# A change to a kernel

A Trainium2 kernel in Tile. Each change is traced through the code before it is run; then its result is given, and at the end why.

## The inputs

From the reference program:

~~~python
D_MODEL = 1024
BATCH = 1
SEQ = 256
DEPTH = 1
HEAD_DIM = 64
N_HEADS_A = 8
N_KV_A = 2
GQA_GROUP = N_HEADS_A // N_KV_A
N_HEADS_B = 8
WIDTH_A = N_HEADS_A * HEAD_DIM
WIDTH_B = N_HEADS_B * HEAD_DIM
KV_WIDTH_A = N_KV_A * HEAD_DIM
IN_WIDTH = WIDTH_A + 2 * KV_WIDTH_A + 3 * WIDTH_B
D_FF = 2816
CONV_WIDTH = 3
GRID_W = 64
ROPE_THETA = 10000.0
ROPE_AXIS_DIM = HEAD_DIM // 2
Q_BLOCK = 128
DIL_BLOCK = 64
DILATED_PATTERNS = ((128, 1), (512, 4), (2048, 16))
NORM_EPS = 1e-6
NEG_INF = -1e30
DEPTH_2 = 2
CTX_LEN = 256
ATT_HEADS = 8
ATT_HEAD_DIM = 64
ATT_QK_DIM = ATT_HEADS * 2 * ATT_HEAD_DIM
ATT_V_DIM = ATT_HEADS * 2 * ATT_HEAD_DIM
ROPE_BASE = 10000.0
ROPE_PAIRS = ATT_HEAD_DIM // 4
SSD_D_INNER = 2 * D_MODEL
SSD_HEAD_DIM = 64
SSD_HEADS = SSD_D_INNER // SSD_HEAD_DIM
SSD_GROUPS = 8
SSD_STATE = 128
SSD_CONV = 5
SSD_CHUNK = 128
SSD_CONV_DIM = SSD_D_INNER + 2 * SSD_GROUPS * SSD_STATE
D_FF_2 = 4 * D_MODEL
N_BRANCH = 2
N_MOD = 6
_drawn_inputs = setup_inputs
def setup_inputs(seed=0):
    out = dict(first_inputs(seed))
    for name, value in second_inputs(seed + 1).items():
        if name != "x":
            out[name + "_2"] = value
    return out
def setup_inputs(seed=0):
    import zlib
    import numpy as np
    out = dict(_drawn_inputs(seed))
    spreads = {}
    factors = {'conv_b': 4.52,
     'norm_mix_g_2': 4.553,
     'conv_b_2': 8.0,
     'ssd_d_2': 8.0,
     'ssd_norm_g_2': 7.683,
     'lambda_q1_2': 4.79,
     'lambda_k1_2': 8.0,
     'lambda_q2_2': 8.0,
     'lambda_k2_2': 8.0,
     'attn_subln_g_2': 8.0}
    for name, (base, spread) in spreads.items():
        noise = np.random.default_rng([zlib.crc32(name.encode()), seed]).standard_normal(out[name].shape)
        drawn = base * np.exp(spread * noise) if base else spread * noise
        out[name] = __import__('jax').numpy.asarray(drawn.astype(out[name].dtype))
    for name, factor in factors.items():
        out[name] = (out[name] * factor).astype(out[name].dtype)
    return out
~~~

## The kernel

This version passes the check below. Parts that the changes do not touch are left out, as marked.

~~~python
import math
from contextlib import ExitStack
from itertools import islice
import numpy as np
import concourse.bacc as bacc
import concourse.bass as bass
import concourse.tile as tile
from concourse import mybir
from concourse.bass_utils import run_bass_kernel_spmd
F32 = mybir.dt.float32
F32R = mybir.dt.float32r
I32 = mybir.dt.int32
# ... lines 13 to 18 left out
P = 128
# ... lines 20 to 51 left out
ROPE1 = np.arange(64).reshape(2, 2, 16).transpose(1, 0, 2).reshape(-1)
SOON = 250
CUTS = [slice(a, b) for a, b in ((0, 2), (2, 4), (4, 6), (6, 8))]
NWARM = 12
NEED_ROWS = 3
B1_STEP = [7] * 12 + [2.8] * 6
# ... lines 58 to 65 stand in the diff
    ([("ga", 0), ("ga", 1), ("ga", 2), ("ga", 3), ("gs", 0)],
     [[("ao", 0)], [("ao", 1)], [("ao", 2)], [("ao", 3)], [("gs", 1)], [], [("gs", 2)], [("gs", 3)]]),
)
class Stream:
    def __init__(self, gen, carry=False):
        self.gen, self.credit, self.carry = gen, 0, carry
    def run(self, columns):
        self.credit = columns + (self.credit if self.carry else 0)
        while self.credit > 0:
            n = next(self.gen, None)
            if n is None:
                break
            self.credit -= n
class Build:
# ... lines 80 to 82 left out
    def pool(self, name, bufs=1, space=None, reuse=None, side=None):
        kw = {} if side is None else {"side": side}
        if space is not None:
# ... lines 86 to 91 left out
        raw = self.wraw.tile([P, 8, 256], F32, tag="raw", name="raw")
# ... lines 93 to 112 left out
        raw = self.wraw.tile([P, 8, 256], F32, tag="raw", name="raw")
        nc.sync.dma_start(raw, src)
        hi = pool.tile([P, 8, 256], F32R, tag="whB", name="whB", bufs=bufs)
# ... lines 116 to 129 left out
    def mm2_g(self, outs, w, x, tok, k0=0, start=True, stop=True):
        kw = dict(skip_group_check=True)
        for k in range(8):
            xh, xl = x[0](k0 + k, tok), x[1](k0 + k, tok)
            for m in range(2):
                whi, wlo = w[m]
                self.mmul(outs[m], whi[:, k, :], xh, stop=False,
                          start=start and k == 0 and (m == 0 or outs[0].tensor is not outs[1].tensor), **kw)
# ... lines 138 to 140 left out
    def mm2(self, *args, **kw):
        for _ in self.mm2_g(*args, **kw):
            pass
    def mmA(self, *args, **kw):
        for _ in self.mmA_g(*args, **kw):
            pass
    def mmH_g(self, out, w, m, x, segs, **kw):
        for t in segs:
            yield from self.mmA_g(out[:, t], w, m, x, t, **kw)
    def mmH(self, *args, **kw):
        for _ in self.mmH_g(*args, **kw):
# ... lines 152 to 162 left out
    def mmB(self, *args, **kw):
        for _ in self.mmB_g(*args, **kw):
# ... lines 165 to 169 left out
    def soon(self):
        return self.tc.high_priority(offset=SOON)
# ... lines 172 to 180 left out
        for _ in range(3):
# ... lines 182 to 199 left out
        ps = self.psA.tile([P, 512], F32, tag="A", name="psw")
        for _ in range(n):
            self.mmul(ps[:, :P], self.one1, self.one1, start=True, stop=True)
    def rstd(self, accs, n, dim, pool, between=None, root=True):
# ... lines 204 to 230 left out
        pr = self.psC.tile([P, 512], F32, tag="C", name="psr")
# ... lines 232 to 251 left out
        self.wraw = es.enter_context(self.pool("wraw", 3))
        self.hp = es.enter_context(self.pool("hp"))
        self.dr = es.enter_context(self.pool("dr", space=DRAM))
        self.mm = es.enter_context(self.pool("mm", 3, space=PSUM))
        self.psA = es.enter_context(self.pool("psA", 2, space=PSUM))
        self.psB = es.enter_context(self.pool("psB", 1, space=PSUM))
        self.psC = es.enter_context(self.pool("psC", 1, space=PSUM))
        self.psD = es.enter_context(self.pool("psD", 1, space=PSUM))
# ... lines 260 to 292 left out
        for _ in self.ada_g(l, j, pool, (self.psD, "D")):
# ... lines 294 to 297 left out
        raw = pool.tile([P, 8, 256], F32, tag="araw", name="araw", bufs=2)
        self.nc.sync.dma_start(raw, self.a["ada"][l, i])
        return raw
    def ada_g(self, l, j, pool, psum, pend=None, raws=()):
        nc = self.nc
        raws = list(raws)
        ps = psum[0].tile([P, 512], F32, tag=psum[1], name="psada")
        for i in range(2):
            raw = raws.pop(0) if raws else self.ada_load1(l, 2 * j + i, pool)
            for kk in range(2):
                for q in range(4):
                    self.mmul(ps[32 * q:32 * q + 32, i * 256:(i + 1) * 256], self.cs[:, 2 * q + kk, :],
                                     raw[:, 2 * q + kk, :], start=kk == 0, stop=kk == 1,
                                     skip_group_check=True)
                yield 1024
        sb = pool.tile([P, 512], F32, tag="adasb", name="adasb")
        nc.scalar.copy(sb, ps)
        def later():
            pt = psum[0].tile([P, 512], F32, tag=psum[1], name="psadat")
            for i in range(4):
                self.transpose(pt[:, i * 128:(i + 1) * 128], sb[:, i * 128:(i + 1) * 128])
            m = self.mod[l][:, 4 * j:4 * j + 4, :]
            nc.vector.tensor_reduce(
                out=m, in_=pt.rearrange("p (t q r) -> p t r q", t=4, q=4)[:, :, 0:2, :], axis=AX.X, op=ADD)
            nc.vector.tensor_tensor(out=m, in0=m, in1=blast(self.vec(f"adab{l}", 4 * j, 4), 2), op=ADD)
        if pend is None:
            later()
        else:
            pend.append(later)
    def modcoef(self, l, which, g, col):
        nc = self.nc
        t = self.cp.tile([P, 8], F32, tag=f"A{which}{col}", name="Acoef")
# ... lines 330 to 332 left out
    def block1(self, xl, xc):
        nc, a = self.nc, self.a
        S = 256
        tk = slice(0, S)
        self.pin = True
        with ExitStack() as es:
            wk = es.enter_context(self.pool("b1", reuse="tile", side="right"))
            wf = es.enter_context(self.pool("wf", side="right"))
            ea = es.enter_context(ExitStack())
            wa = ea.enter_context(self.pool("b1a", reuse="tile"))
# ... lines 343 to 345 left out
            raw = self.wraw.tile([P, 8, 256], F32, tag="raw", name="raw")
            wkv = [wf.tile([P, 8, 256], F32R, tag=n, name=n, bufs=2) for n in ("whB", "wlB")]
# ... lines 348 to 350 left out
            acc = wa.tile([P, S], F32, name="sqa")
            pw = self.psC.tile([P, 512], F32, tag="C", name="psw")
            for _ in range(NWARM):
                self.mmul(pw[:, :P], self.one1, self.one1, start=True, stop=True)
            pskv = self.mm.tile([P, 512], F32, tag="mm", name="pskv")
            with self.tc.manual_schedule(engines={ENG.DVE, ENG.Activation}):
                for ks in CUTS:
# ... lines 358 to 363 left out
                    for t in range(2):
                        for _ in self.mmB_g(pskv[:, t * 256:(t + 1) * 256], wkv, hx, slice(t * 128, (t + 1) * 128),
                                            range(ks.start, ks.stop), t == 0):
                            pass
                for k in range(8):
                    if k == 0:
                        nc.scalar.activation(out=acc, in_=xl[:, k, :], func=AF.Square)
                    else:
                        sq = wa.tile([P, S], F32, tag="sq", name="sq", bufs=4)
# ... lines 373 to 376 left out
            rp = wa.tile([P, 256], F32, name="rp")
# ... lines 378 to 380 left out
            for nm, g in (("q", "qag"), ("k", "kag")):
                gc = wa.tile([P, 2, 64], F32, name="gc" + nm)
                gs = wa.tile([P, 2, 64], F32, name="gs" + nm)
# ... lines 384 to 391 left out
            qT = {nm: wa.tile([P, n, S], F32, name="T" + nm) for nm, n in (("qa", 4), ("qb", 4))}
            kT = {"ka": [wa.tile([P, 2, S], F32, name=f"Tka{i}") for i in range(2)], "kb": [xc[:, 4 * i:4 * i + 4, :] for i in range(2)]}
# ... lines 394 to 397 left out
            vA = wa.tile([P, 2, 128], F32, name="vA")
            vB = wa.tile([P, 2, 512], F32, name="vB")
            sq8 = wa.tile([P, 2, 8], F32, name="sq8")
            pend = []
            def flush():
                while pend:
                    pend.pop(0)()
# ... lines 405 to 409 left out
            def hstat(ps, n):
                sq = wa.tile([P, 2, 4, 64], F32, tag="hsq", name="hsq", bufs=2)[:, :, :n]
                nc.scalar.activation(out=sq, in_=ps, func=AF.Square)
                ms = wa.tile([P, 2, n], F32, tag=f"hms{n}", name="hms", bufs=2)
                nc.vector.tensor_reduce(out=ms, in_=sq, axis=AX.X, op=ADD)
                nc.vector.scalar_tensor_tensor(out=ms, in0=ms, scalar=1.0 / 64, in1=blast(rve, n), op0=MUL, op1=ADD)
                return self.rsqrt(ms.rearrange("p t h -> p (t h)"), wa, 2 * n, tag=f"hn{n}").rearrange("p (t h) -> p t h", t=2)
            def rope(ps, n, tab):
                gc, gs = tab
                y = wa.tile([P, 2, 4, 64], F32, tag="hy", name="hy", bufs=2)[:, :, :n]
                nc.vector.tensor_tensor(out=y, in0=ps, in1=b4(gc, n), op=MUL)
                y2 = wa.tile([P, 2, 4, 64], F32, tag="hy2", name="hy2")[:, :, :n]
                for x in range(2):
                    nc.vector.tensor_tensor(out=y2[:, :, :, 32 * x:32 * x + 32], in0=ps[:, :, :, 32 - 32 * x:64 - 32 * x],
                                            in1=b4(gs[:, :, 32 * x:32 * x + 32], n), op=MUL)
                nc.vector.tensor_tensor(out=y, in0=y, in1=y2, op=ADD)
                return y
            def products(ci):
                w = self.wloadB(a["w_in"][ci], wf, 2) if ci != 7 else w1
# ... lines 429 to 435 stand in the diff
            def turn4(y, dsts, scale=None):
                pt = self.mm.tile([P, 512], F32, tag="mm", name="ptq")
                for i in range(2):
                    for t in range(2):
                        self.transpose(pt[:, i * 256 + t * 128:i * 256 + t * 128 + 128], y[:, t, i * 128:(i + 1) * 128])
                p3 = pt.rearrange("p (i t) -> p i t", i=2)
                for rows, dst in dsts:
                    if scale is None:
# ... lines 444 to 447 left out
            def qk_g(ci, nm, q):
                ps = yield from products(ci)
                ps = ps.rearrange("p (t h d) -> p t h d", t=2, h=4)
                with self.soon():
                    y = qk_norm(ps, nm, q)
                def later():
                    js = slice(2 * q, 2 * q + 2)
                    dsts = [(slice(0, P), qT[nm][:, js, :])] if nm in qT else [(hrow[i], kT[nm][i][:, js, :]) for i in range(2)]
                    with self.soon():
                        turn4(y.rearrange("p t h d -> p t (h d)"), dsts, None if nm == "qa" else self.v1(nm + "c"))
                    ready.add((nm, q))
                pend.append(later)
            def qk_norm(ps, nm, q):
# ... lines 461 to 464 left out
                else:
                    if nm == "qb":
                        nc.vector.tensor_scalar(out=rs, in0=rs, scalar1=0.125, scalar2=None, op0=MUL)
                    y = wa.tile([P, 2, 4, 64], F32, tag="hy", name="hy", bufs=2)
                    nc.vector.tensor_tensor(out=y, in0=ps, in1=h64(rs), op=MUL)
                return y
            def v_g(ci, q):
                ps = yield from products(ci)
# ... lines 473 to 475 left out
                ready.add(("vb", q))
            def kv():
                p3 = pskv.rearrange("p (t c) -> p t c", t=2)
                for t in range(2):
                    nc.scalar.activation(out=vA[:, t, :], in_=p3[:, t, 128:], func=AF.Identity, scale=rt[:, t:t + 1])
# ... lines 481 to 487 stand in the diff
            mix = {"a": [wk.tile([P, 4, S], F32R, name="m" + n) for n in ("hi", "lo")]}
            sm, o, ss = {}, {}, {}
            for grp in "ab":
                sm[grp] = wk.tile([P, 2, 8], F32, name="sm" + grp)
                o[grp] = wk.tile([P, 2, 8, 64], F32, tag="o", name="o" + grp, bufs=2)
                ss[grp] = wk.tile([P, 2, 2], F32, name="ss" + grp)
            po = {}
            def scores(grp, h):
                j, i = h // 2, h % 2
                q_, k_ = (qT["qa"][:, j, :], kT["ka"][i][:, h // 4, :]) if grp == "a" else (qT["qb"][:, j, :], kT["kb"][i][:, j, :])
                ps = self.psA.tile([P, 512], F32, tag="A", name="pss")
                s3 = ps.rearrange("p (t k) -> p t k", t=2)
                for t in range(2):
                    self.mmul(s3[:, t, :], q_[:, t * 128:(t + 1) * 128], k_, start=True, stop=True)
                pr = wa.tile([P, 2, 256], F32, tag="pr", name="pr", bufs=3)
                mx = wa.tile([P, 2], F32, tag="mx", name="mx", bufs=3)
                if grp == "a":
                    nc.vector.tensor_reduce(out=mx, in_=s3, axis=AX.X, op=MAX, negate=True)
                    nc.vector.tensor_tensor(out=mx, in0=mx, in1=sq8[:, :, h], op=MUL)
                    src, sc = s3, [sq8[:, t, h:h + 1] for t in range(2)]
                else:
                    bt = wa.tile([P, 2, 256], F32, tag="bt", name="bt", bufs=2)
                    nc.sync.dma_start(bt, a["alibi"][h])
                    nc.vector.tensor_tensor(out=pr, in0=s3, in1=bt, op=ADD)
                    nc.vector.tensor_reduce(out=mx, in_=pr, axis=AX.X, op=MAX, negate=True)
                    src, sc = pr, [1.0, 1.0]
                for t in range(2):
                    nc.scalar.activation(out=pr[:, t, :], in_=src[:, t, :], func=AF.Exp, scale=sc[t],
                                         bias=mx[:, t:t + 1], accum_out=sm[grp][:, t, h:h + 1])
                return pr
            def turn(pr):
                pt = self.psB.tile([P, 512], F32, tag="B", name="ptp")
                for kt in range(2):
                    for t in range(2):
                        self.transpose(pt[:, kt * 256 + t * 128:kt * 256 + t * 128 + 128], pr[:, t, kt * 128:(kt + 1) * 128])
                pT = wa.tile([P, 2, 256], F32, tag="pT", name="pT", bufs=2)
                nc.scalar.copy(pT, pt.rearrange("p (a b) -> p a b", a=2))
                return pT
            def weigh(grp, h, pT):
                q, hh = h // 4, h % 4
                if hh == 0:
                    po[grp, q] = (self.psC if q == 0 else self.psD).tile([P, 512], F32, tag="CD"[q], name="po")
                ps = po[grp, q]
                for t in range(2):
                    for kt in range(2):
                        v = vA[:, kt, q * 64:(q + 1) * 64] if grp == "a" else vB[:, kt, h * 64:(h + 1) * 64]
                        self.mmul(ps[:, t * 256 + hh * 64:t * 256 + hh * 64 + 64], pT[:, kt, t * 128:(t + 1) * 128], v,
                                  start=kt == 0, stop=kt == 1, skip_group_check=True)
                if hh == 3:
                    hs = slice(4 * q, 4 * q + 4)
                    s = sm[grp][:, :, hs]
                    nc.vector.reciprocal(out=s, in_=s)
                    nc.vector.tensor_tensor(out=o[grp][:, :, hs], in0=ps.rearrange("p (t h d) -> p t h d", t=2, h=4), in1=h64(s), op=MUL)
                    for t in range(2):
                        junk = wk.tile([P, 256], F32, tag="junk", name="junk")
                        nc.scalar.activation(out=junk, in_=o[grp][:, t, hs].rearrange("p h d -> p (h d)"), func=AF.Square,
                                             accum_out=ss[grp][:, t, q:q + 1])
                if h == 7:
                    v = wk.tile([P, 2], F32, name="mv" + grp)
                    nc.vector.tensor_tensor(out=v, in0=ss[grp][:, :, 0], in1=ss[grp][:, :, 1], op=ADD)
                    nc.vector.tensor_scalar(out=v, in0=v, scalar1=1.0 / 512, scalar2=EPS, op0=MUL, op1=ADD)
                    r = self.rsqrt(v, wk, 2, tag="mr" + grp)
                    og = wk.tile([P, 512], F32, tag="og", name="og")
                    nc.sync.dma_start(og, a["oab"]["ab".index(grp)])
                    for t in range(2):
                        v = o[grp][:, t].rearrange("p h d -> p (h d)")
                        nc.vector.scalar_tensor_tensor(out=v, in0=v, scalar=r[:, t:t + 1], in1=og, op0=MUL, op1=MUL)
            def mixed(grp, parts=range(2)):
                if grp == "b":
# ... lines 557 to 563 stand in the diff
                                           o[grp][:, t].rearrange("p h d -> p (h d)")[:, (2 * i + m) * 128:(2 * i + m + 1) * 128])
                    ins = self.split(mhi[:, 2 * i:2 * i + 2], mlo[:, 2 * i:2 * i + 2], pt.rearrange("p (m t) -> p m t", m=2))
                return ins
            wo, pso = {}, {}
            def wout_g(c, half):
                if half == 0:
                    w = self.wloadB(a["w_out"][c], wf, 2)
                    wo[c] = [[v[:, :, m * 128:(m + 1) * 128] for v in w] for m in range(2)]
                    pso[c] = self.mm.tile([P, 512], F32, tag="mm", name="psx")
                for m in range(2):
                    for k in range(4 * half, 4 * half + 4):
                        whi, wlo = wo[c][m]
                        out = pso[c][:, m * 256:(m + 1) * 256]
                        xh, xl_ = [v[:, k - 4 * half, :S] for v in mix["ab"[half]]]
                        self.mmul(out, whi[:, k, :], xh, start=k == 0 and m == 0, stop=False, skip_group_check=True)
                        self.mmul(out, whi[:, k, :], xl_, start=False, stop=False, skip_group_check=True)
                        self.mmul(out, wlo[:, k, :], xh, start=False, stop=k == 7, skip_group_check=True)
                        yield 768
            def stream():
                ad = (n for j in range(NADA) for n in self.ada_g(0, j, wk, (self.mm, "mm"), pend))
                yield from v_g(7, 0)
                yield from qk_g(0, "qa", 0)
                for job in ((qk_g, 1, "qa", 1), (qk_g, 3, "qb", 0), (qk_g, 5, "kb", 0), (qk_g, 4, "qb", 1), (qk_g, 6, "kb", 1), (v_g, 8, 1)):
                    yield from job[0](*job[1:])
                    yield from islice(ad, 2)
                yield from islice(ad, 2)
                flush()
                for c in range(2):
                    yield from wout_g(c, 0)
                yield from ad
                flush()
            bg = Stream(stream(), True)
            bg.run(13 * 768)
            pn = self.psC.tile([P, 512], F32, tag="C", name="pst")
            for t in range(2):
                self.mmul(pn[:, t:t + 1], acc[:, t * 128:(t + 1) * 128], self.one1[:, :1], start=True, stop=True,
                          skip_group_check=True)
            rv = wa.tile([P, 2], F32, name="rv")
            nc.vector.tensor_scalar(out=rv, in0=pn[:, :2], scalar1=1.0 / 1024, scalar2=EPS, op0=MUL, op1=ADD)
            rve = wa.tile([P, 2], F32, name="rve")
            nc.vector.tensor_scalar(out=rve, in0=rv, scalar1=EPS, scalar2=None, op0=MUL)
            with self.soon():
                rt = self.rsqrt(rv, wa, 2, tag="rt")
                kv()
            self.ada_start(wk)
            units = [(g, h) for g in "ab" for h in range(8)]
            need = {("a", 0): [("qa", 0)], ("a", 4): [("qa", 1)], ("b", 0): [("qb", 0), ("kb", 0)], ("b", 4): [("qb", 1), ("kb", 1)]}
            n, prs, pts = len(units), {}, {}
            for i in range(n + 2):
                step = B1_STEP[i] * 256
                if i < n:
                    while not all(v in ready for v in need.get(units[i], [])):
                        bg.run(256)
                    if units[i] in need:
                        bg.credit = 0
                        bg.run(NEED_ROWS * 768)
                        bg.credit = 0
                    with self.soon():
                        prs[i] = scores(*units[i])
                bg.run(step)
                if i > 1:
                    grp, h = units[i - 2]
                    while grp == "b" and ("vb", h // 4) not in ready:
                        bg.run(256)
                    with self.soon():
                        weigh(grp, h, pts.pop(i - 2))
                bg.run(step)
# ... lines 631 to 642 stand in the diff
            with self.soon():
                ins = mixed("b")
            with self.tc.issue_after(ins):
                w2 = self.wload(a["w_out"][2])
            mx = [lambda k, t, i=i: mix["ab"[k // 4]][i][:, k % 4, t] for i in range(2)]
            ew = self.es.enter_context(ExitStack())
            wq = ew.enter_context(self.pool("sq2", reuse="tile"))
            sq_ = wq.tile([P, 2, S], F32, name="sqs")
            for c in range(4):
                if c < 2:
                    for _ in wout_g(c, 1):
# ... lines 654 to 659 left out
                else:
                    ps = self.mm.tile([P, 512], F32, tag="mm", name="psx")
                    for m in range(2):
                        if c == 3 and m == 1:
                            ps1 = self.mm.tile([P, 512], F32, tag="mm", name="psx")
# ... lines 665 to 690 left out
            pu = [self.mm.tile([P, 512], F32, tag="mm", name="psu") for _ in range(2)]
# ... lines 692 to 701 left out
        with ExitStack() as es:
# ... lines 703 to 717 left out
            pend = []
            ghi = wk.tile([P, 22, S], F32R, name="ghi")
            glo = wk.tile([P, 22, S], F32R, name="glo")
            for m in range(22):
                ys = []
                if m > 1:
                    w = self.wload(a["w_up"][m], after=after if m == 3 else ())
                    ps = self.mm.tile([P, 512], F32, tag="mm", name="psu")
                    us = [ps[:, i * 256:(i + 1) * 256] for i in range(2)]
                    if m == 2:
                        self.mm2(us, w, hx, tk)
                    else:
                        for i in range(2):
                            self.mmA(us[i], w, i, hx, tk)
                else:
                    us = [wk.tile([P, S], F32, tag=f"cy{i}", name="cu", bufs=4) for i in range(2)]
                    with self.tc.issue_after(after[1]):
                        for i in range(2):
                            nc.vector.tensor_tensor(out=us[i], in0=pu[m][:, i * 256:(i + 1) * 256], in1=rs, op=MUL)
                for i, u in enumerate(us):
                    ci = 2 * m + i
                    y = wk.tile([P, S], F32, tag=f"cy{i}", name="cy", bufs=4)
                    nc.scalar.activation(out=y, in_=u, func=AF.Identity, scale=self.v1("cw", 44 + ci, 1),
                                         bias=self.v1("cb", ci, 1))
                    nc.vector.scalar_tensor_tensor(out=y[:, 1:], in0=u[:, :S - 1], scalar=self.v1("cw", ci, 1),
                                                   in1=y[:, 1:], op0=MUL, op1=ADD)
                    nc.vector.scalar_tensor_tensor(out=y[:, :S - 1], in0=u[:, 1:], scalar=self.v1("cw", 88 + ci, 1),
# ... lines 745 to 749 left out
                while pend:
                    pend.pop()()
                if m in ADA_UP:
                    for _ in self.ada_g(0, NADA + ADA_UP.index(m), wk, (self.psD, "D"), pend):
# ... lines 754 to 758 left out
            accs, A = [], self.modcoef(0, 1, self.vec("nmix0"), 0)
            xa = wk.tile([P, 8, 256], F32, tag="araw", name="xa", bufs=2)
            for c in range(4):
                ps = [self.mm.tile([P, 512], F32, tag="mm", name=f"psd{m}") for m in range(2)]
                for k0, nk in ((0, 8), (8, 8), (16, 6)):
                    w = self.wload(a["w_down"][c, :, k0:k0 + nk, :], nk=nk)
                    for m in range(2):
                        self.mmA(ps[m][:, :S], w, m, gx, tk, nk=nk, k0=k0, start=k0 == 0, stop=k0 == 16)
                for m in range(2):
                    nc.vector.tensor_tensor(out=xl[:, 2 * c + m, :], in0=ps[m][:, :S], in1=xl[:, 2 * c + m, :], op=ADD)
                self.settle(xl[:, 2 * c:2 * c + 2, :], c, accs, lambda c: wk.tile([P, 512], F32, tag="sq" + "0113"[c], name="sqx"), xa, A)
# ... lines 770 to 776 stand in the diff
                    ad = self.ada_g(0, 11, wk, (self.psD, "D"))
                    self.run_g(ad, 2)
            first = self.lead(0, h0, accs, xa, [ad], wd)
        return h0, first
    def modulated(self, wk, x, t0, A, B, hi, lo):
        nc = self.nc
# ... lines 783 to 785 left out
        for k in range(8):
            nc.vector.tensor_scalar(out=xa[:, k, :], in0=x[:, k, :], scalar1=A[:, k:k + 1], scalar2=None, op0=MUL)
# ... lines 788 to 792 left out
    def mix_h(self, l, x, col, wk, h):
        A = self.modcoef(l, 1, self.vec(f"nmix{l}"), col)
        self.modulated(wk, x, 256 * col, A, lambda k: self.mod[l][:, k, col:col + 1], *h)
    def settle(self, x2, c, accs, tile, xa=None, A=None):
# ... lines 797 to 812 left out
        for m in range(2 if xa is not None else 0):
            k = 2 * c + m
            nc.vector.tensor_scalar(out=xa[:, k, :], in0=x2[:, m], scalar1=A[:, k:k + 1], scalar2=None, op0=MUL)
# ... lines 816 to 831 left out
    def run_g(self, g, n=99):
        for _ in islice(g, n):
            pass
    def lead_w(self, l, w):
        raw = self.wraw.tile([P, 8, 256], F32, tag="raw", name="raw")[:, :, :64]
# ... lines 837 to 839 left out
    def lead(self, l, h, accs, xa, ads, wd):
# ... lines 841 to 844 left out
        pd = self.mm.tile([P, 512], F32, tag="mm", name="psdt")
        pk = self.mm.tile([P, 512], F32, tag="mm", name="psk2")
# ... lines 847 to 851 left out
        if l == 0:
            pq = self.mm.tile([P, 512], F32, tag="mm", name="psq2")
# ... lines 854 to 859 left out
        for ad in ads:
            self.run_g(ad)
# ... lines 862 to 868 left out
    def dt_g(self, l, ps, rows, lat_only):
# ... lines 870 to 877 left out
        pt = self.psB.tile([P, 512], F32, tag="B", name="ptdt")
        for c in range(4):
            self.transpose(pt[:, c * 128:(c + 1) * 128], src[:, c * 128:(c + 1) * 128])
        pt = pt.rearrange("p (c j h) -> p c j h", c=4, j=2)
        (v, e), (w1, q), (da, an) = [
            [t[:, :256].rearrange("p (c h) -> p c h", c=4), t[:, 256:].rearrange("p (c h) -> p c h", c=4)] for t in (T("dve"), T("dwq"), T("dda"))]
        nc.vector.tensor_tensor(out=v, in0=pt[:, :, 0], in1=bmid(rows[:, 0, :], 4), op=ADD)
# ... lines 885 to 905 left out
        pc = self.psD.tile([P, 512], F32, tag="D", name="pscs")
# ... lines 907 to 915 left out
        pt = self.psB.tile([P, 512], F32, tag="B", name="ptcs")
# ... lines 917 to 919 left out
        pd = self.psD.tile([P, 512], F32, tag="D", name="psdec")
# ... lines 921 to 929 left out
    def attention(self, l, hx, NQ, psd, psk, psq, wq):
# ... lines 931 to 934 left out
        with ExitStack() as es:
# ... lines 936 to 968 left out
                    ps = self.mm.tile([P, 512], F32, tag="mm", name="psv2")
# ... lines 970 to 973 left out
            def qk_g(h):
# ... lines 975 to 991 left out
                    ps = self.mm.tile([P, 512], F32, tag="mm", name="psk2")
# ... lines 993 to 999 left out
                    ps = self.mm.tile([P, 512], F32, tag="mm", name="psq2")
                    yield from self.mmA_g(ps[:, :NQ], w, 0, hx, slice(0, NQ))
                else:
                    ps = psq
                    yield from self.mmA_g(ps[:, lat], w, 0, hx, lat)
# ... lines 1005 to 1009 left out
            def products():
                for h in range(1, 8):
                    yield from qk_g(h)
                    if h < 7:
                        yield from v_g((h + 1) // 2, (h % 2,))
                for job, tags in zip(PLAN[l][0], 3 * (("khh0", "khh1"), ("klo0", "qhl0"))):
                    yield from self.fill_g(l, [job], hx, None, NQ, wk, tags)
            nu = 2 if lat_only else 4
            groups = [[0], [1]] if lat_only else [[0], [1], [2, 3]]
            head = {}
            def scores(h, us):
                if us[0] == 0:
                    head[h] = (wk.tile([P, 2, 4], F32, tag="sm", name="sm", bufs=2), wk.tile([P, 4], F32, tag="nr", name="nr", bufs=2),
                               self.psC.tile([P, 512], F32, tag="C", name="po2"))
                sm, nr, po = head[h]
                qhl, khh, klo = qk[h]
                n = len(us)
                kw = 512 // n
                pr = []
                for c in range(2):
                    ps = self.psA.tile([P, 512], F32, tag="A", name="pss2")
                    pt_ = wk.tile([P, 512], F32, tag=f"pr{c}", name="pr2", bufs=2)
                    mx = wk.tile([P, 2], F32, tag=f"mx{c}", name="mx2", bufs=2)
                    for i, u in enumerate(us):
                        o, qs, kt = ps[:, i * kw:(i + 1) * kw], slice(u * 128, (u + 1) * 128), slice(512 - kw, 512)
                        self.mmul(o, qhl[c][:, qs], khh[c][:, kt], start=True, stop=False)
                        self.mmul(o, qhl[c][:, qs], klo[c][:, kt], start=False, stop=True)
                    nc.vector.tensor_reduce(out=mx[:, :n], in_=ps.rearrange("p (a b) -> p a b", a=n), axis=AX.X, op=MAX)
                    nc.vector.tensor_scalar(out=mx[:, :n], in0=mx[:, :n], scalar1=-0.125, scalar2=None, op0=MUL)
                    for i, u in enumerate(us):
                        nc.scalar.activation(out=pt_[:, i * kw:(i + 1) * kw], in_=ps[:, i * kw:(i + 1) * kw], func=AF.Exp,
                                             scale=0.125, bias=mx[:, i:i + 1], accum_out=sm[:, c, u:u + 1])
                    pr.append(pt_)
                u0, u1 = us[0], us[-1] + 1
                nc.vector.reciprocal(out=nr[:, u0:u1], in_=sm[:, 1, u0:u1])
                nc.vector.scalar_tensor_tensor(out=nr[:, u0:u1], in0=sm[:, 0, u0:u1], scalar=nlam, in1=nr[:, u0:u1],
                                               op0=MUL, op1=MUL)
                for i, u in enumerate(us):
                    sl = slice(i * kw, (i + 1) * kw)
                    nc.vector.scalar_tensor_tensor(out=pr[0][:, sl], in0=pr[1][:, sl], scalar=nr[:, u:u + 1],
                                                   in1=pr[0][:, sl], op0=MUL, op1=ADD)
                return pr[0]
            def turn(pr):
                pb = self.psB.tile([P, 512], F32, tag="B", name="ptp2")
                for i in range(4):
                    self.transpose(pb[:, i * 128:(i + 1) * 128], pr[:, i * 128:(i + 1) * 128])
                pT = wk.tile([P, 4, 128], F32, tag="pT", name="pT2", bufs=2)
                nc.scalar.copy(pT, pb.rearrange("p (a b) -> p a b", a=4))
                return pT
            def weigh(h, us, pT):
                V = Vs[h // 2][0]
                ve = slice((h % 2) * 128, (h % 2) * 128 + 128)
                po = head[h][2]
                nk = 4 // len(us)
                for i, u in enumerate(us):
                    for kt in range(nk):
                        self.mmul(po[:, u * 128:(u + 1) * 128], pT[:, i * nk + kt, :], V[:, 4 - nk + kt, ve],
                                  start=kt == 0, stop=kt == nk - 1)
            def headnorm(h):
                sm, nr, po = head[h]
                ss = wk.tile([P, 4], F32, tag="ss", name="ss", bufs=2)
                junk = wk.tile([P, 128], F32, tag="junk", name="junk")
                for u in range(nu):
                    nc.scalar.activation(out=junk, in_=po[:, u * 128:(u + 1) * 128], func=AF.Square, accum_out=ss[:, u:u + 1])
                s0 = sm[:, 0, :nu]
                nc.vector.tensor_tensor(out=nr[:, :nu], in0=s0, in1=s0, op=MUL)
                nc.vector.tensor_scalar(out=ss[:, :nu], in0=ss[:, :nu], scalar1=1.0 / 128, scalar2=None, op0=MUL)
                nc.vector.scalar_tensor_tensor(out=ss[:, :nu], in0=nr[:, :nu], scalar=EPS, in1=ss[:, :nu], op0=MUL, op1=ADD)
                rs = self.rsqrt(ss[:, :nu], wk, nu)
                o2 = wk.tile([P, 4, 128], F32, tag="o2", name="o2", bufs=2)
                nc.vector.tensor_tensor(out=o2[:, :nu, :], in0=po[:, :nu * 128].rearrange("p (u e) -> p u e", u=nu),
                                        in1=blast(rs, 128), op=MUL)
                return o2
            def headout(h, o2):
                pb = self.psD.tile([P, 512], F32, tag="D", name="pto2")
                for u in range(nu):
                    self.transpose(pb[:, u * 128:(u + 1) * 128], o2[:, u, :])
                if not lat_only or h % 2 == 0:
                    head["o"] = (self.op.tile([P, 512], F32R, tag="op", name="ahi"), self.op.tile([P, 512], F32R, tag="op", name="alo"))
                ohi, olo = head["o"]
                o = slice((h % 2) * 256, (h % 2) * 256 + 256) if lat_only else slice(0, 512)
                ahi, alo = ohi[:, o], olo[:, o]
                nc.scalar.activation(out=ahi, in_=pb[:, :NQ], func=AF.Identity, scale=gsub)
                nc.vector.scalar_tensor_tensor(out=alo, in0=pb[:, :NQ], scalar=gsub, in1=ahi.bitcast(F32), op0=MUL, op1=SUB)
                att.append((ahi, alo))
# ... lines 1095 to 1097 left out
            for _ in qk_g(0):
                pass
            for _ in v_g(0, (1, 0)):
                pass
            self.pin = True
            bg = Stream(products())
            step = (24 * 512 * 2 + 24 * NQ) / (3 * len(groups))
            units = [(h, us) for h in range(8) for us in groups]
            n, prs, pts, done = len(units), {}, {}, None
            for i in range(n + 2):
                if i < n:
# ... lines 1109 to 1132 stand in the diff
    def att_out_g(self, l, hx, att, NQ, c, wk, saved):
        nc, a = self.nc, self.a
        tq = slice(0, NQ)
        ax = (lambda k, t: att[k][0][:, t], lambda k, t: att[k][1][:, t])
        ths = []
        if saved:
# ... lines 1139 to 1142 left out
        else:
            yield from self.gate_g(l, "ga", hx, NQ, c, wk, ("th", "th"), ths, None)
        w = self.wload(a["w_ao"][l, c])
        for m in range(2):
            t = slice(m * NQ % 512, m * NQ % 512 + NQ)
            if t.start == 0:
                ps = self.mm.tile([P, 512], F32, tag="mm", name="psao")
            yield from self.mmA_g(ps[:, t], w, m, ax, tq)
            if t.stop == 512:
                th = ths.pop(0)
# ... lines 1153 to 1158 left out
    def gate_g(self, l, g, hx, NQ, c, wk, tags, ths, dst):
# ... lines 1160 to 1162 left out
        for m in range(2):
            t = slice(m * NQ % 512, m * NQ % 512 + NQ)
            if t.start == 0:
                ps = self.mm.tile([P, 512], F32, tag="mm", name="ps" + g)
            yield from self.mmA_g(ps[:, t], w, m, hx, tq)
            if t.stop == 512:
# ... lines 1169 to 1171 left out
                if dst is not None:
                    nc.scalar.dma_start(self.rows(dst, c, m, NQ), self.cols(th, NQ))
    def fill_g(self, l, jobs, hx, att, NQ, wk, tags=("th", "th")):
        for job, c in jobs:
            if job in ("o", "ao"):
                yield from self.att_out_g(l, hx, att, NQ, c, wk, job == "ao")
            else:
                yield from self.gate_g(l, job, hx, NQ, c, wk, tags, [], self.gsd if job == "gs" else self.t2d)
    def ssd(self, l, hx, NQ, att):
# ... lines 1181 to 1183 left out
        self.yd = None if lat_only else self.dr.tile([8, P, 512], F32, tag="yd", name="yd")
        ys = []
        SQ = self.ssq = self.cp.tile([P, 512], F32, tag="ssq", name="ssq")
        with ExitStack() as es:
# ... lines 1188 to 1205 left out
            def front_g(g):
# ... lines 1207 to 1209 left out
                ps = self.mm.tile([P, 512], F32, tag="mm", name="psB")
                yield from self.mmA_g(ps, w, 0, hx, slice(0, 512))
                conv(ps, 512, 16 + g, BT)
                ps = self.mm.tile([P, 512], F32, tag="mm", name="psC")
                yield from self.mmA_g(ps[:, tq], w, 1, hx, tq)
# ... lines 1215 to 1217 left out
                for j in range(2):
                    t = wk.tile([P, 512], F32, tag=f"xT{j}", name="xT", bufs=2)
                    pool, tag = (self.psA, "A") if g == 0 and j else (self.mm, "mm")
                    ps = pool.tile([P, 512], F32, tag=tag, name="psxs")
                    yield from self.mmA_g(ps, w, j, hx, slice(0, 512))
# ... lines 1223 to 1225 left out
            def z_g(g, us):
                w = self.wload(a["w_z"][l, g])
                for j in range(2):
                    t = slice(j * NQ % 512, j * NQ % 512 + NQ)
                    if t.start == 0:
                        ps = self.mm.tile([P, 512], F32, tag="mm", name="psz")
                    yield from self.mmA_g(ps[:, t], w, j, hx, tq)
                    if t.stop == 512:
# ... lines 1234 to 1236 left out
                        us.append(u)
            fronts = {}
            for _ in front_g(0):
                pass
            def products(g, us):
                if g < 7:
                    yield from front_g(g + 1)
                yield from z_g(g, us)
                yield from self.fill_g(l, PLAN[l][1][g], hx, att, NQ, wk)
                if g == 7:
                    self.so = [self.so_g(l, ys, NQ, 0, 0)]
                    for _ in range(6):
                        yield next(self.so[0][1])
            self.pin = True
            nch = 2 if lat_only else 4
            for g in range(8):
                us = []
                bg = Stream(products(g, us))
# ... lines 1255 to 1263 stand in the diff
                Bt = wk.tile([P, 4, 128], F32, tag="Bt", name="Bt", bufs=1)
                nc.scalar.copy(Bt, pb.rearrange("p (c n) -> p c n", c=4))
                pcb = self.psC.tile([P, 512], F32, tag="C", name="pscb")
                for c in range(nch):
                    ck = slice(c * 128, (c + 1) * 128)
                    self.mmul(pcb[:, ck], BT[:, ck], CT[:, ck], start=True, stop=True)
                bg.run(step)
# ... lines 1271 to 1276 left out
                for c2 in range(2):
# ... lines 1278 to 1286 left out
                    bg.run(step)
# ... lines 1288 to 1293 left out
                def state(xw, c, d0, d1, ps=None, stop=True):
                    start = ps is None
                    if start:
                        ps = self.psD.tile([P, 512], F32, tag="D", name="psst")
# ... lines 1298 to 1300 left out
                def advance(ps, c, d, h):
                    t = wk.tile([P, 4, 64], F32, tag="hst", name="hst", bufs=7)
                    src = ps[:, d * 256:(d + 1) * 256].rearrange("p (h e) -> p h e", h=4)
                    if h is None:
# ... lines 1305 to 1335 left out
                def output(c, E, R):
                    if c % 2 == 0 or not lat_only:
                        py_[0] = self.psA.tile([P, 512], F32, tag="A", name="psy").rearrange("p (j t) -> p j t", j=2)
                    py = py_[0]
                    for j in range(2):
                        ops = [(xd[c][:, 0], E[:, 1])] + [(hin[d, c], R[:, d]) for d in range(2) if hin[d, c] is not None]
# ... lines 1342 to 1352 left out
                order = (2, 3, 0, 1)[4 - nch:]
                ready = {}
                xw = wx(2, 0, 2)
                bg.run(step)
# ... lines 1357 to 1363 left out
                bg.run(step)
# ... lines 1365 to 1424 left out
            ps = [(self.psA if c == 1 and j else self.mm).tile([P, 512], F32, tag="A" if c == 1 and j else "mm", name="psso")
                  for j in range(NQ // 256)]
# ... lines 1427 to 1434 left out
    def merge_mlp(self, l, hx, ys, NQ, xsrc, es_x, es_op):
# ... lines 1436 to 1443 left out
        with ExitStack() as es:
# ... lines 1445 to 1499 left out
            A = [self.modcoef(l, 4, self.vec(f"nmlp{l}"), col) for col in cols]
            B = lambda col, k, n=1: self.mod[l][:, 24 + k:24 + k + n, col]
# ... lines 1502 to 1514 left out
                ps = self.mm.tile([P, 512], F32, tag="mm", name="pso")
# ... lines 1516 to 1544 left out
        with ExitStack() as es:
# ... lines 1546 to 1554 left out
                ps = self.mm.tile([P, 512], F32, tag="mm", name="psm1")
# ... lines 1556 to 1573 left out
                        ps = self.mm.tile([P, 512], F32, tag="mm", name="psm1")
# ... lines 1575 to 1591 left out
                        ps = self.mm.tile([P, 512], F32, tag="mm", name="psm2")
# ... lines 1593 to 1607 left out
            if last:
                pss = [[self.mm.tile([P, 512], F32, tag="mm", name="psm1") for m in range(2)],
                       [self.psA.tile([P, 512], F32, tag="A", name="psm1") for m in range(2)]]
# ... lines 1611 to 1618 left out
            else:
                up1(0, ctx, w1[0])
                ad = self.ada_g(1, 0, ar, (self.psD, "D"), raws=[self.ada_load1(1, 0, ar)])
# ... lines 1622 to 1632 left out
            if not last:
# ... lines 1634 to 1637 left out
                ad = self.ada_g(1, 11, ar, (self.psD, "D"))
# ... lines 1639 to 1655 left out
    def layer(self, l, xs, h, first, es_x, es_new):
        nc = self.nc
        NQ = 512 if l == 0 else 256
# ... lines 1659 to 1672 left out
    def run(self):
        nc, a = self.nc, self.a
        self.setup()
        ex = ExitStack()
        xp = ex.enter_context(self.pool("x0", side="right"))
        xl = xp.tile([P, 8, 256], F32, name="xl")
        self.vb1 = xp.tile([P, B1_N], F32, name="vb1")
        nc.scalar.dma_start(self.vb1, a["vb1"])
        xc = xp.tile([P, 8, 256], F32, name="xc")
        h, first = self.block1(xl, xc)
        ex1 = ExitStack()
        xs, h, first = self.layer(0, [xl, xc], h, first, ex, ex1)
        if self.stop == "l0":
            nc.sync.dma_start(a["out"], xs[0])
            nc.sync.dma_start(a["outc"], xs[1])
            ex1.close()
            return
        ex2 = ExitStack()
        self.layer(1, xs, h, first, ex1, ex2)
        ex2.close()
# ... lines 1693 to 1696 left out
    b1 = np.zeros((P, B1_N), np.float32)
# ... lines 1698 to 1809 left out
~~~

## The check

Each version is built for the chip and then run in the instruction-level simulator with its race detector on. The run must end, and the outputs must be finite and agree with the reference within bounds. A version can fail by a data race, a semaphore race, a deadlock, NaN or inf, wrong values, a read of memory that it has not written, or a refusal by the build. The simulator fills memory that was never written with NaN and refuses most reads of bytes that still belong to an earlier tile. Tile gives a tile its slot at its first write; tiles of one tag take their slots in the order in which the code first writes them, while other ready work may be reordered; a deadlock over slots is found when the kernel is built.

## Change 1, to the kernel above

~~~diff
--- before.py
+++ after.py
@@ -58,8 +58,8 @@
 FL = (4, 6)
 U0, U1 = 6, 4
 AF_K = 5
-NADA = 4
-ADA_UP = (8, 10, 12, 15, 18)
+NADA = 5
+ADA_UP = (8, 11, 14, 17)
 DT_STEP = (1, 3, 4, 5, 6, 7, 8)
 PLAN = (
     ([("gs", 0), ("gs", 1), ("gs", 2)], [[("o", 0)], [("o", 1)], [("o", 2)], [("o", 3)], [], [], [], [("gs", 3)]]),
@@ -429,7 +429,7 @@
                 ps = self.mm.tile([P, 512], F32, tag="mm", name="psqk")
                 for t in range(2):
                     for i, n in enumerate(self.mmB_g(ps[:, t * 256:(t + 1) * 256], w, hx, slice(t * 128, (t + 1) * 128))):
-                        if t == 1 and i in FL and ci != 7 and pend:
+                        if t == 1 and i in FL and ci not in (7, 0) and pend:
                             pend.pop(0)()
                         yield n
                 return ps
@@ -481,7 +481,7 @@
                 ps = p3[:, :, :128].rearrange("p t (h d) -> p t h d", h=2)
                 rs = hstat(ps, 2)
                 y = rope(ps, 2, tabs["k"])
-                yd = wa.tile([P, 2, 2, 2, 64], F32, tag="hy2", name="yd")
+                yd = wa.tile([P, 2, 2, 2, 64], F32, tag="pr", name="yd", bufs=3)
                 for i in range(2):
                     nc.vector.tensor_tensor(out=yd[:, :, :, i, :], in0=y, in1=h64(rs), op=MUL)
                 pend.append(lambda: turn4(yd.rearrange("p t b i d -> p t (b i d)"), [(hrow[i], kT["ka"][i]) for i in range(2)]))
@@ -557,7 +557,7 @@
                     mix["b"] = [self.hp.tile([P, 8, 512], F32R, tag="h" + n, name="m" + n) for n in ("hi", "lo")]
                 mhi, mlo = [v[:, :, :S] for v in mix[grp]]
                 for i in parts:
-                    pt = (self.mm if grp == "a" else self.psA).tile([P, 512], F32, tag="mm" if grp == "a" else "A", name="ptm")
+                    pt = self.psA.tile([P, 512], F32, tag="A", name="ptm")
                     for m in range(2):
                         for t in range(2):
                             self.transpose(pt[:, m * 256 + t * 128:m * 256 + t * 128 + 128],
@@ -631,12 +631,9 @@
                 with self.soon():
                     if 0 < i <= n:
                         pts[i - 1] = turn(prs.pop(i - 1))
-                    if i == 11:
-                        mixed("a", (0,))
+                    if i in (11, 12):
+                        mixed("a", (i - 11,))
                 bg.run(step)
-                if i == 11:
-                    with self.soon():
-                        mixed("a", (1,))
             ea.close()
             self.whl = self.es.enter_context(self.pool("whl", 4, reuse="tile"))
             bg.run(1e9)
@@ -770,7 +767,7 @@
                 while pend:
                     pend.pop()()
                 if c < 2:
-                    for _ in self.ada_g(0, NADA + 5 + c, wk, (self.psD, "D"), pend):
+                    for _ in self.ada_g(0, NADA + len(ADA_UP) + c, wk, (self.psD, "D"), pend):
                         pass
                 elif c == 2:
                     wd = self.lead_w(0, wk.tile([P, 8, 128], F32R, name="wdt"))
@@ -1109,24 +1106,28 @@
                     h, us = units[i]
                     while h not in qk:
                         bg.run(256)
-                    prs[i] = scores(h, us)
+                    with self.soon():
+                        prs[i] = scores(h, us)
                 if i in DT_STEP:
                     next(dt, None)
                 bg.run(step)
-                if done is not None:
-                    headout(*done)
-                    done = None
-                if i > 1:
-                    h, us = units[i - 2]
-                    weigh(h, us, pts.pop(i - 2))
-                    if us[-1] == nu - 1:
-                        done = (h, headnorm(h))
+                with self.soon():
+                    if done is not None:
+                        headout(*done)
+                        done = None
+                    if i > 1:
+                        h, us = units[i - 2]
+                        weigh(h, us, pts.pop(i - 2))
+                        if us[-1] == nu - 1:
+                            done = (h, headnorm(h))
                 bg.run(step)
-                if 0 < i <= n:
-                    pts[i - 1] = turn(prs.pop(i - 1))
+                with self.soon():
+                    if 0 < i <= n:
+                        pts[i - 1] = turn(prs.pop(i - 1))
                 bg.run(step)
             bg.run(2 * step)
-            headout(*done)
+            with self.soon():
+                headout(*done)
             bg.run(1e9)
             self.pin = False
         return att
@@ -1255,9 +1256,9 @@
                 total = 48 * NQ + (24 * (1536 + NQ) if g < 7 else 0) + 48 * NQ * sum(2 if j == "o" else 1 for j, _ in PLAN[l][1][g])
                 if g == 7:
                     total += 36 * NQ
-                step = total / (9 + 2 * nch)
+                step = total / ((9 if g else 11) + 2 * nch)
                 BT, CT, xT = fronts.pop(g)
-                bg.run(step)
+                bg.run(step if g else 3 * step)
                 pb = self.psB.tile([P, 512], F32, tag="B", name="ptB")
                 for c in range(4):
                     self.transpose(pb[:, c * 128:(c + 1) * 128], BT[:, c * 128:(c + 1) * 128])
~~~

### Trace

1. The diff, hunk by hunk.
 - Constants: `NADA` 4→5; `ADA_UP` goes from five entries to four.
 - `products`: ci 0 no longer pops `pend`, as ci 7 already did not.
 - `kv`: `yd` moves from tag "hy2" to tag "pr", bufs 3.
 - `mixed`: `ptm` always comes from `psA`, tag "A".
 - Unit loop: `mixed("a")` part 0 at i=11, part 1 at i=12.
 - Down projection: index `NADA + len(ADA_UP) + c`.
 - `attention`: scores, weigh, headnorm, turn and headout go under `soon()`.
 - `ssd`: for g=0 the step divisor is `11 + 2 * nch` and the first run is `3 * step`.

2. Are all twelve ada blocks still made once? The stream makes j=0..4. The up loop makes `NADA + ADA_UP.index(m)` = 5..8 at m=8, 11, 14, 17, all below 22. The down loop makes 5+4+0=9 and 10, then `ada_g(0, 11, ...)`. That is 0..11 without gap or repeat.

3. Does the missing pop at ci 0 leave `ready` unfilled? After `bg.run(13 * 768)` the stream is still inside ci 7. `kv()` appends its turn, and ci 0 appends qa0. In ci 1 at t=1, i=4 pops the ka turn and i=6 pops qa0, which adds ("qa", 0). Both precede `scores("a", 0)` in code. The `while not all(...)` loop drives the stream to that point, so ka and qa0 are written before their first read.

4. `yd` is [P,2,2,2,64], 512 fp32 per partition, the same as `pr` [P,2,256]; the tag does not grow. It is the first "pr" tile. The fourth tile of the tag, scores of unit 2, needs its slot, and the transposes of `yd` are in code before unit 0. On "hy2", with one slot, the rope of qa0 would now have met an unreleased `yd`; the move removes that. The "hy" tag has two slots: kv's y is freed by the `yd` multiply, qa0's y by its turn in ci 1, and qa1's y reuses kv's slot.

5. Does part 1 of `mixed("a")` now come after a read of mix a by `wout_g(c, 0)`? That needs a column count. The body of `mmB_g` is left out; `13 * 768`, `NEED_ROWS * 768` and FL up to 6 fit eight yields of 768 per t, so 12288 per ci. Wout begins after eight ci (98304) and fourteen ada yields (14336): 112640.

6. The runs. At i=0 readiness comes at 36096; the credited 2304 leads to 38912. Twelve runs of 1792 for i=0..3 target 60416 and reach 60928. At i=4 the position becomes 63232, and twelve runs target 84736 and reach 84992. At i=8 it becomes 87296; through i=11 the target is 108800, reaching 109568. At i=12 kb1 is ready (popped near 105472), and 2304 takes three ada yields to 112640.

7. Now step is 716.8. The first run of i=12 flushes and issues wout k=0; credit is −51.2. The second issues k=1; credit is −102.4. Then `mixed("a", (1,))` writes chunks 2 and 3, and the third run issues k=2. Part 0 covers chunks 0 and 1 and was issued at i=11. So each chunk is written before it is read, chunk 2 just ahead of the run that reads it. The margin is thin and depends on the unseen yield size, yet the printed constants give the right order.

8. `psA` has two slots. `ptm` follows `turn` and is released by its `split`; the `pss` of scores is released by the exps of the same unit in group a, and by the add into `pr` in group b. No tile of tag "A" is held over a later first write, so the order of the tag closes.

9. The fifth ada block: after the flush j=3 has two yields done. `yield from ad` then copies j=3 into "adasb", appends its `later`, runs j=4 and copies j=4 into "adasb" before the final `flush()`. `wk` has bufs=1 and "adasb" gives no bufs, so the j=4 copy must wait for the j=3 transposes, which stand later in code. Can those run?

10. Their `pt` needs an "mm" slot, out of three. `pso[0]` and `pso[1]` hold two until `wout_g(c, 1)`, and ps of j=4 holds the third until its blocked copy. Within the ada work alone this is a cycle. It opens if `pso[0]` is released: its second half needs mix b (psA, hp) and weights already loaded, and nothing printed ties it to ada. Those matmuls stand later on TensorE than the blocked transposes, so the order must be changed around them, which Tile permits for ready work. What `self.pin` does in `mmul` is left out; a strict code order there would make the cycle real.

11. When does that tail issue? Runs of i=12..17 add about 12902 columns, covering the 12288 of wout and barely one ada yield. The rest comes in `bg.run(1e9)` after `ea.close()`. The tiles involved are in `wk` and `mm`, not in `wa`, so the closed pool does not touch them.

12. Attention: `soon()` changes priority only; dependencies follow code order. At the last trip `done` is set by headnorm of head 7 and read by the final `headout`. Generator calls stay outside the blocks, so products keep their priority. Tags A, B, C and D keep the same code order.

13. Ssd g=0 with nch=4: divisor 19, first run 3 steps, so two extra steps match the added two in 11. Here the run sizes decide only interleaving, and `fronts.pop(g)` for g=0 is filled by the earlier `front_g(0)`.

14. Weighing: no data ordering fault appears. The riskiest new read, wout k=2 of mix a, is closed by `if i in (11, 12)` with `mixed("a", (i - 11,))` ahead of the last `bg.run(step)`. The one open danger is the "adasb"/"mm" wait of steps 9 and 10, which printed lines leave an exit from through `wout_g(c, 1)`. The forecast is a pass, with deadlock the main alternative.

Verdict before the run: it passes the check (chance of passing: 64 in 100).

### Result

The version deadlocked.

~~~text
DeadlockException: Deadlock detected!
Tile whB_1653 (needed by I-1655, InstTensorCopy from kernel.py::168) is waiting for a slot of tag 'whB' (without tag= or offset=, a tile's tag is its name) of pool 'wf' (bufs=2); all of that tag's slots are held by whB_1348, whB_1450.
Tile raw_1760 (needed by I-1761, InstDMACopy from kernel.py::93) is waiting for a slot of tag 'raw' (without tag= or offset=, a tile's tag is its name) of pool 'wraw' (bufs=3); all of that tag's slots are held by raw_1613, raw_1651, raw_1659.
Tile psadat_1583 (needed by I-1584, InstMatmult from kernel.py::270) is waiting for a slot of tag 'mm' of pool 'mm' (bufs=3); all of that tag's slots are held by psada_1560, psx_1354, psx_1456.
Tile adasb_1581 (needed by I-1582, InstTensorCopy from kernel.py::314) is waiting for a slot of tag 'adasb' (without tag= or offset=, a tile's tag is its name) of pool 'b1' (bufs=1); all of that tag's slots are held by adasb_1558.
If the tiles on a line above must be live at the same time, raise bufs= for their tag or give some of them another tag.
  line 1805, in kernel: with tile.TileContext(nc) as tc:
~~~

## Trying a fix

Steps 9 and 10 found it: adasb_1581 waits for adasb_1558, whose transposes need psadat_1583, while psada_1560, psx_1354 and psx_1456 hold all three mm slots. The fourth block's `later` must run before the fifth block takes a tile; splitting the generator supplies that without more SBUF.

~~~diff
--- before.py
+++ after.py
@@ -581,5 +581,5 @@
                         yield 768
             def stream():
-                ad = (n for j in range(NADA) for n in self.ada_g(0, j, wk, (self.mm, "mm"), pend))
+                ad = (n for j in range(NADA - 1) for n in self.ada_g(0, j, wk, (self.mm, "mm"), pend))
                 yield from v_g(7, 0)
                 yield from qk_g(0, "qa", 0)
@@ -592,4 +592,6 @@
                     yield from wout_g(c, 0)
                 yield from ad
+                flush()
+                yield from self.ada_g(0, NADA - 1, wk, (self.mm, "mm"), pend)
                 flush()
             bg = Stream(stream(), True)
~~~

With two mm slots held by the psx tiles, the third now passes in turn from psada of j=3 to its psadat, then to psada of j=4 and its psadat; adasb is free before its next copy. The fourteen interleaved ada yields still fit the sixteen of four blocks, so the order of mix a and wout is unchanged. No tile grows. The remaining risk is a later fault in attention or ssd, which the build had not reached. Chance of passing: 80 in 100.

The patched version passed the check.

The run confirms that the split cures the fault for the check; the patched version was not run on a chip. It makes the j=4 matmuls wait until the j=3 transposes and their reduction have freed the one free "mm" slot, and keeps the fifth block. "must run before the fifth block takes a tile" is too strong: a second "adasb" slot would let the j=4 copy free its "mm" slot first, if the space allows.

## Why change 1 failed

The rule comes from the message: a tile waits while every slot of its tag is held. With `NADA = 4`, j=3 was the last block, so its copy freed the "mm" slot that its own `psadat` then took. No further block could take that slot before the transposes.

What kept the second halves of wout behind the blocked transposes is not printed; `self.pin` is a likely reason. The whB and raw waits are likely downstream.

On a chip. The build stops while the instructions are being ordered, so no program exists and nothing reaches a chip.

The trace in hindsight. Step 10 went wrong. It let the cycle open because "nothing printed ties it to ada", assuming that the second-half matmuls would be moved ahead of the blocked transposes.

That exit needed work standing after `bg.run(1e9)`: `mixed("b")`, then `for _ in wout_g(c, 1)`, then a reader of the accumulator. The freedom to reorder ready work was taken as a promise that all of this would be ordered first. With `self.pin = True` set near the start of `block1`, nothing printed supported the promise, and the step itself noted that strict order makes the cycle real. Step 14 nevertheless ranked the deadlock below a pass.

The patched version does not have this fault. The recounts of steps 5 to 7 and 11 hold, given step 5's assumed yields of the unprinted `mmB_g`: 112640 columns before wout, and 12288 for its first halves.

To carry over. When a change adds a block to a stream whose deferred `later` needs a slot, count the slots of each tag at the `flush()`, long-lived accumulators included. Do not count on work that stands later in the code to free one, unless the code shows that it can be ordered ahead of the tile that waits.
